# A change to a kernel

A Trainium2 kernel in Tile. Each change is traced through the code before it is run; then its result is given, and at the end why.

## The inputs

From the reference program:

~~~python
D_MODEL = 1024
BATCH = 1
SEQ = 512
DEPTH = 2
CHUNK = 64
N_MIXERS = 2
N_CONV_LAYERS = (DEPTH + 1) // 2
N_SSD_LAYERS = DEPTH // 2
N_MOD = 6
EPS = 1e-6
SC_WIDTH = 3
M_EXPAND = 2
M_D_INNER = M_EXPAND * D_MODEL
M_HEAD_DIM = 64
M_N_HEADS = M_D_INNER // M_HEAD_DIM
M_N_GROUPS = 8
M_HEADS_PER_GROUP = M_N_HEADS // M_N_GROUPS
M_D_STATE = 128
M_CONV_WIDTH = 4
M_CONV_DIM = M_D_INNER + 2 * M_N_GROUPS * M_D_STATE
M_IN_DIM = M_D_INNER + M_CONV_DIM + M_N_HEADS
SSD_CHUNK = CHUNK
D_FF = -(-8 * D_MODEL // (3 * 256)) * 256
kernel_name = "hybrid_shortconv_ssd_streaming_trunk"
_drawn_inputs = setup_inputs
def setup_inputs(seed: int = 0) -> dict:
    key = jax.random.key(seed)
    ks = jax.random.split(key, 20)
    f32 = jnp.float32
    nrm = lambda k, shape, scale: jax.random.normal(k, shape, f32) * scale
    dt_init = jnp.exp(jax.random.uniform(ks[11], (N_SSD_LAYERS, M_N_HEADS), f32,
                                         np.log(1e-3), np.log(1e-1)))
    return {
        "x": nrm(ks[0], (BATCH, SEQ, D_MODEL), 1.0),
        "c": nrm(ks[1], (BATCH, D_MODEL), 1.0),
        "ada_w": nrm(ks[2], (D_MODEL, DEPTH * N_MOD * D_MODEL), 0.5 * D_MODEL ** -0.5),
        "ada_b": nrm(ks[3], (DEPTH * N_MOD * D_MODEL,), 0.02),
        "norm_g": 1.0 + nrm(ks[4], (DEPTH, 4, D_MODEL), 0.02),
        "a_w_in": nrm(ks[5], (N_CONV_LAYERS, D_MODEL, 3 * D_MODEL), D_MODEL ** -0.5),
        "a_conv_w": nrm(ks[6], (N_CONV_LAYERS, SC_WIDTH, D_MODEL), SC_WIDTH ** -0.5),
        "a_w_out": nrm(ks[7], (N_CONV_LAYERS, D_MODEL, D_MODEL), D_MODEL ** -0.5),
        "m_w_in": nrm(ks[8], (N_SSD_LAYERS, D_MODEL, M_IN_DIM), D_MODEL ** -0.5),
        "m_conv_w": nrm(ks[9], (N_SSD_LAYERS, M_CONV_WIDTH, M_CONV_DIM), M_CONV_WIDTH ** -0.5),
        "m_conv_b": nrm(ks[10], (N_SSD_LAYERS, M_CONV_DIM), 0.02),
        "m_dt_bias": dt_init + jnp.log(-jnp.expm1(-dt_init)),
        "m_a_log": jnp.log(jax.random.uniform(ks[12], (N_SSD_LAYERS, M_N_HEADS), f32, 1.0, 16.0)),
        "m_d": 1.0 + nrm(ks[13], (N_SSD_LAYERS, M_N_HEADS), 0.1),
        "m_norm_g": 1.0 + nrm(ks[14], (N_SSD_LAYERS, M_D_INNER), 0.02),
        "m_w_out": nrm(ks[15], (N_SSD_LAYERS, M_D_INNER, D_MODEL), M_D_INNER ** -0.5),
        "f_w_in": nrm(ks[16], (DEPTH, D_MODEL, 2 * D_FF), D_MODEL ** -0.5),
        "f_w_out": nrm(ks[17], (DEPTH, D_FF, D_MODEL), D_FF ** -0.5),
    }
def setup_inputs(seed=0):
    import zlib
    import numpy as np
    out = dict(_drawn_inputs(seed))
    spreads = {}
    factors = {'norm_g': 2.715, 'm_conv_b': 8.0, 'm_d': 28.264, 'm_norm_g': 42.831}
    for name, (base, spread) in spreads.items():
        noise = np.random.default_rng([zlib.crc32(name.encode()), seed]).standard_normal(out[name].shape)
        drawn = base * np.exp(spread * noise) if base else spread * noise
        out[name] = __import__('jax').numpy.asarray(drawn.astype(out[name].dtype))
    for name, factor in factors.items():
        out[name] = (out[name] * factor).astype(out[name].dtype)
    return out
~~~

## The kernel

This version passes the check below. Parts that the changes do not touch are left out, as marked.

~~~python
from contextlib import ExitStack
import concourse.bass as bass
import concourse.tile as tile
from concourse import mybir
from concourse.masks import make_identity, make_upper_triangular
from concourse._compat import with_exitstack
F32 = mybir.dt.float32
F32R = mybir.dt.float32r
AF = mybir.ActivationFunctionType
ALU = mybir.AluOpType
AX = mybir.AxisListType
PSUM = bass.MemoryType.PSUM
DRAM = bass.MemoryType.DRAM
P = 128
T = 512
D = 1024
KD = D // P
DFF = 2816
NF = DFF // P
DIN = 2048
NH = 32
HD = 64
NG = 8
NCH = 4
EPS = 1e-6
PE_ENGINE = mybir.EngineType.PE
HALVES = (slice(0, 256), slice(256, 512))
FULL = slice(0, 512)
MUL, ADD, SUB = ALU.mult, ALU.add, ALU.subtract
# ... lines 30 to 36 left out
):
    nc = tc.nc
    dma = nc.sync.dma_start
    dma_s = nc.scalar.dma_start
    act, dve, pe, pool = nc.scalar, nc.vector, nc.tensor, nc.gpsimd
    consts = ctx.enter_context(tc.tile_pool(name="consts", bufs=1))
    ps = ctx.enter_context(tc.tile_pool(name="ps", bufs=4, space=PSUM))
    dram = ctx.enter_context(tc.tile_pool(name="dram", bufs=1, space=DRAM))
    tmp = ctx.enter_context(tc.tile_pool(name="tmp", bufs=4))
    wst_p = ctx.enter_context(tc.tile_pool(name="wst", bufs=2))
    whl_p = ctx.enter_context(tc.tile_pool(name="whl", bufs=4))
    hp = ctx.enter_context(tc.tile_pool(name="hp", bufs=1))
    def mm_ps(name):
        return ps.tile([P, T], F32, tag="mm", name=name, bufs=4)
    def aux_ps(name, shape=(P, T)):
        return ps.tile(list(shape), F32, tag="aux", name=name, bufs=4)
# ... lines 53 to 60 left out
    eps_t = consts.tile([P, 1], F32, name="eps")
    pool.memset(eps_t, EPS)
    cols1 = consts.tile([P, 112], F32, name="cols1")
    cols2 = consts.tile([P, P], F32, name="cols2")
    cols3 = consts.tile([P, P], F32, name="cols3")
    csil = consts.tile([P, KD], F32, name="csil")
    norm_c = cols1[:, 8:72]
    acw = cols1[:, 72:96]
    mng = cols1[:, 96:112]
    adab = cols2[:, 0:96]
    mcb = cols2[:, 96:128]
# ... lines 72 to 79 stand in the diff
        d_rows = stage[:16, 3, :].rearrange("p (a b) -> p a b", b=HD)
        d16 = stage[:16, 4, 0:2]
        dma_s(stage[0:16, 0, :], m_norm_g.rearrange("i (r p) -> (i r) p", p=P))
        dma_s(stage[:32, 1, :], m_conv_b.rearrange("i (r p) -> (i r) p", p=P))
        dma_s(stage[:, 2, :], m_conv_w.rearrange("i k (r p) -> (i k r) p", p=P))
        dma_s(d16, m_d.rearrange("i (r p) -> (i r) p", p=2))
# ... lines 86 to 95 stand in the diff
    xt = [hp.tile([P, D], F32, name=f"x{t}", tag=f"x{t}") for t in range(4)]
    blocks = consts.tile([P, P], F32, name="blocks")
    pick = consts.tile([P, 4], F32, name="pick")
    def row32():
        return tmp.tile([P, 32], F32, tag="row32", name="row32", bufs=3)
    def ada_units():
        unit = row32()
        dve.tensor_reduce(unit, ident.rearrange("p (g i) -> p i g", g=4), axis=AX.X, op=ADD)
        dve.tensor_copy(blocks.rearrange("p (c i) -> p c i", c=4), unit.unsqueeze(1).to_broadcast([P, 4, 32]))
        dve.tensor_reduce(pick, ident.rearrange("p (g i) -> p g i", g=4), axis=AX.X, op=ADD)
# ... lines 106 to 109 left out
    def ada_finish(sums, dst):
        pt = aux_ps("ada_ps")
        pe.matmul(pt[:, :32], blocks, sums, start=True, stop=True)
        own = row32()
# ... lines 114 to 116 left out
    def ada_madd(acc, w, k):
        if k == 0:
            dve.tensor_scalar(acc, w, csil[:, 0:1], None, MUL)
        else:
            dve.scalar_tensor_tensor(acc, w, csil[:, k:k + 1], acc, MUL, ADD)
    ada_p = []
    def ada_load(col0, kh):
        st = ada_p[0].tile([P, 2, 512], F32, tag="ada", name="ada_st")
        dma(st, ada_w[kh * 256:(kh + 1) * 256, col0:col0 + 512].rearrange("(k p) f -> p k f", p=P))
        return st
    def ada_set(col0):
        acc = ada_p[0].tile([P, 512], F32, tag="acc", name="ada_acc", bufs=2)
        for kh in range(4):
# ... lines 130 to 133 left out
    def ada_fin(col0, sums):
        q = col0 // P
        m = mods[:, q:q + 8]
        ada_finish(sums, m)
        dve.tensor_add(m, m, adab[:, q:q + 8])
        s, kind = divmod(q // 8, 3)
        if kind == 1:
            dve.scalar_tensor_tensor(acol[:, s * 8:s * 8 + 8], m, 1.0, ncol(s, 0, 0, 8), ADD, MUL)
        elif kind == 2:
            dve.tensor_mul(gcol[:, s * 8:s * 8 + 8], m, ncol(s, 1, 0, 8))
# ... lines 144 to 148 left out
        res = []
# ... lines 150 to 160 left out
        acc = ada_p[0].tile([P, 2, P], F32, tag="acc", name="ada0", bufs=2)
        m2 = mods[:, 0:16].rearrange("p (a b) -> p a b", b=8)[:, :, j]
        b2 = adab[:, 0:16].rearrange("p (a b) -> p a b", b=8)[:, :, j]
        pa = aux_ps("ada_pe")
# ... lines 165 to 179 left out
        sums = small(2)
# ... lines 181 to 188 left out
    def load_w(srcs, nk=KD, k0=0, later=None, into=None):
        st = wst_p.tile([P, 8, 256], F32, tag="wst", name="wst")
        o = 0
        for m, c0, n in srcs:
            dma(st[:, :nk, o:o + n], m[k0 * P:(k0 + nk) * P, c0:c0 + n].rearrange("(k p) f -> p k f", p=P))
            o += n
        res = [] if into is None else into
        for b in range(o // P):
            w = whl_p.tile([P, 2, 8, P], F32R, tag="whl", name="whl")
            sw = st[:, :nk, b * P:(b + 1) * P]
            if later is None:
                split_w(sw, w, nk)
            else:
                later.append((lambda sw=sw, w=w: act.copy(w[:, 0, :nk, :], sw),
                              lambda sw=sw, w=w: dve.tensor_tensor(w[:, 1, :nk, :], sw,
                                                                   w[:, 0, :nk, :].bitcast(F32), SUB)))
            res.append(w)
        return res
    def load_wo(m, hf, k0, nk, later=None):
        st = wst_p.tile([P, 4, T], F32, tag="wst", name="wsto")
        dma(st[:, :nk, :], m[k0 * P:(k0 + nk) * P, hf * T:(hf + 1) * T].rearrange("(k p) f -> p k f", p=P))
        res = []
        for k in range(0, nk, 2):
            w = whl_p.tile([P, 2, 2, T], F32R, tag="whl", name="whlo")
# ... lines 213 to 218 left out
    def load_lead(srcs, tile4, aside=False):
        if aside:
            halves = [ada_p[0].tile([P, 4, 256], F32, tag="ada", name="wst") for _ in range(2)]
        else:
            st = wst_p.tile([P, 8, 256], F32, tag="wst", name="wst")
            halves = [st[:, 0:4, :], st[:, 4:8, :]]
        o = 0
        for m, c0, n in srcs:
            src = m[:, c0:c0 + n].rearrange("(k p) f -> p k f", p=P)
            if aside:
                for i in range(2):
                    dma(halves[i][:, :, o:o + n], src[:, 4 * i:4 * i + 4, :])
            else:
                dma(st[:, :, o:o + n], src)
            o += n
            if o % P:
                dve.memset(st[:, :, o:o + P - o % P], 0.0)
                o += P - o % P
        res = []
        for b in range(o // P):
            parts = [tile4([P, 2, 4, P], F32R, "whl4") for _ in range(2)]
            for i, w in enumerate(parts):
                split_w(halves[i][:, :, b * P:(b + 1) * P], w, 4)
# ... lines 242 to 248 stand in the diff
        pe.matmul(dst, w_at(w, 1, kk), a[:, 0, sl], start=False, stop=stop)
    def mm_chunk(pst, w, h, sl=FULL, ks=range(KD)):
        for k in ks:
            mm3(pst[:, sl], w, k, h[k], sl, k == 0, k == KD - 1)
    def k_outer(pss, ws, h, sl, order=tuple(range(KD))):
        for k in order:
            for pst, w in zip(pss, ws):
                mm3(pst[:, sl], w, k, h[k], sl, k == order[0], k == order[-1])
    def in_chunk(w, h):
        pst = mm_ps("ip")
        mm_chunk(pst, w, h)
        return pst
    def h_tiles():
        return [hp.tile([P, 2, T], F32R, tag=f"h{j}", name=f"h{j}") for j in range(KD)]
    def rstd(ss, n=1):
        act.activation(ss, ss, AF.Sqrt, bias=eps_t, scale=1.0 / D)
        dve.reciprocal(ss, ss)
    def small(n):
        return tmp.tile([P, n], F32, tag=f"ss{n}", name="ss", bufs=8)
    gate_d = dram.tile([4, KD, P], F32, name="gate_d")
    def put_gates(s):
        pt = aux_ps("ggp")
        pe.transpose(pt[:KD, :P], gcol[:, s * KD:(s + 1) * KD], ident)
        gr = tmp.tile([P, P], F32, tag="gr", name="gr", bufs=1)[:KD, :]
        dve.tensor_copy(gr, pt[:KD, :P])
        dma(gate_d[s], gr)
    def make_gg(s, gg):
        gg = gg()
        dma(gg, gate_d[s].rearrange("j p -> (j p)").partition_broadcast(P))
        return gg
    def make_h(s, j, hj, src, sl):
# ... lines 280 to 285 left out
        return (value, lambda: act.activation(hj[:, 0, sl], src, AF.Identity, bias=mods[:, q:q + 1],
                                       scale=acol[:, s * 8 + j:s * 8 + j + 1]),
# ... lines 288 to 298 left out
m0_0 m1a_0 sq0_0 b1_0 yg0_0 m1b_0 m0_1 sq1_0 rt1_0 yg1_0 m1a_1 sq0_1 rc1_0 x0_0 m1b_1 b1_1 yg0_1
xs0_0 x1_0 m0_2 sq1_1 b3_0 rt1_1 yg1_1 xs1_0 m1a_2 rc1_1 x0_1 rt3_0 sq0_2 m1b_2 x1_1 xs0_1 rc3_0
yg0_2 m0_3 xs1_1 b3_1 xn1_0 rt3_1 b1_2 xn0_0 rc3_1 m1a_3 xn1_1 xn0_1 sq1_2 tr0_0 m1b_3 u0_0 yg1_2
hi0_0 sq0_3 tr0_1 lo0_0 u0_2 u0_1 yg0_3 hi0_1 hi0_2 lo0_1 sq1_3 lo0_2 k0_0 u0_3 tr0_2 rt1_2 yg1_3
hi0_3 u0_4 lo0_3 hi0_4 b1_3 k0_1 rc1_2 x0_2 rt1_3 tr0_3 u0_5 lo0_4 xs0_2 rc1_3 x0_3 hi0_5 k0_2 x1_2
xs0_3 x1_3 xs1_2 xs1_3 b3_2 b3_3 lo0_5 rt3_2 rt3_3 k0_3 rc3_2 u0_6 xn0_2 rc3_3 u0_7 xn0_3 xn1_2
hi0_6 xn1_3 k0_4 hi0_7 tr1_0 lo0_6 lo0_7 u1_0 u1_1 hi1_0 hi1_1 k0_5 lo1_0 tr1_1 lo1_1 u1_2 u1_3
hi1_2 hi1_3 lo1_2 k0_6 tr1_2 lo1_3 u1_4 hi1_4 u1_5 lo1_4 hi1_5 k0_7 tr1_3 lo1_5 u1_6 u1_7 hi1_6
# ... lines 307 to 313 stand in the diff
            for i, (k, wt, kk) in enumerate(ks):
                a = acts[i] if acts else get_act(k)
                for t in tiles:
                    tk = slice(t * P, (t + 1) * P)
                    pst = ys[hf][t]
                    pe.matmul(pst, a[:, 0, tk], wt[:, 0, kk, :], start=k == 0, stop=False)
                    pe.matmul(pst, a[:, 0, tk], wt[:, 1, kk, :], start=False, stop=False)
                    pe.matmul(pst, a[:, 1, tk], wt[:, 0, kk, :], start=False, stop=k == K - 1)
# ... lines 322 to 330 left out
        def by_row():
            ys[0] = [mk[0](f"y0{t}") for t in range(4)]
            ks, later, acts = [], [], []
# ... lines 334 to 347 left out
        class Boundary:
            def __init__(self, tail):
                self.tail = tail
                self.xn = [xn_tile() for _ in range(4)] if s < 3 else None
                self.st = [{} for _ in range(4)]
                self.yg, self.pt, self.u, self.acc = {}, {}, {}, {}
                self.h = h_tiles() if s < 3 else None
            def junk(self, t, hf):
                return self.xn[t][hf] if s < 3 else t2("junk")
            def cols(self, hf):
                return slice(hf * T, (hf + 1) * T)
            def m0(self, _, t):
                mm_tiles(0, self.tail[0], [t])
            def m1a(self, _, t):
# ... lines 362 to 383 stand in the diff
                c = self.cols(hf)
                dve.scalar_tensor_tensor(xt[t][:, c], self.yg[hf, t], self.st[t]["s1"], xt[t][:, c], MUL, ADD)
                if s == 3:
                    dma(out[0, t * P:(t + 1) * P, c], xt[t][:, c])
            def xs(self, hf, t):
                st = self.st[t]
                if hf == 0:
                    st["s4"] = small(2)
                src, ss = xt[t][:, self.cols(hf)], st["s4"][:, hf:hf + 1]
# ... lines 393 to 419 left out
            def u_(self, hi, j):
                u = self.u[hi, j] = tmp.tile([P, 256], F32, tag="uh", name="u", bufs=2)
                src = self.pt[hi, j // 2][:, j % 2 * 256:(j % 2 + 1) * 256]
# ... lines 423 to 428 left out
            def hi(self, hi, j):
                act.copy(self.h[j][:, 0, HALVES[hi]], self.u[hi, j])
            def lo(self, hi, j):
                sl = HALVES[hi]
                dve.tensor_tensor(self.h[j][:, 1, sl], self.u[hi, j], self.h[j][:, 0, sl].bitcast(F32), SUB)
            def k(self, hi, k):
                for i in range(6):
                    if hi == 0 and i == LATE and k < LATE:
                        continue
                    for kk in (range(LATE + 1) if hi == 0 and (i, k) == (LATE, LATE) else (k,)):
                        if kk == 0 and hi == 0:
                            self.acc[i] = mk[1 if i < 4 else 0]("li")
                        mm3(self.acc[i][:, HALVES[hi]], self.ws[i], kk, self.h[kk], HALVES[hi],
                            kk == 0, kk == KD - 1)
            def rest(self, i):
# ... lines 444 to 454 stand in the diff
                bd.ws = lead()
            with tc.manual_schedule(engines={PE_ENGINE, mybir.EngineType.Activation, mybir.EngineType.DVE}):
                if s == 3:
                    for t in range(4):
                        for step in "m0 sq0 b1 yg0 m1a m1b sq1 yg1 rt1 rc1 x0 x1".split():
                            bd.run(f"{step}_{t}")
                    return None
                for step in BOUNDARY:
                    bd.run(step)
                more = after()
            return bd.h, [bd.acc[i] for i in range(6)], bd.rest, more
        return by_row() if s == 2 else pieces(0), pieces(1), finish
    def out_finish(parts):
        first, second, finish = parts
        for part in (first, second):
            for _ in part:
                pass
        return finish()
    ada_sets = []
    for q0 in (16, 0 + 24, 8 + 24, 16 + 24, 48, 56, 64, 72, 80, 88):
        ada_sets += [q0 * P, q0 * P + 512]
    ada_open = []
    def ada_keep(col0, acc):
        if col0 % D == 0:
            ada_open.append((col0, row32()))
        ada_turn(acc, ada_open[-1][1][:, col0 % D // 32:col0 % D // 32 + 16])
    def ada_next(n):
        for _ in range(max(n, 1)):
            if ada_open and (not ada_sets or ada_sets[0] % D == 0):
                ada_fin(*ada_open.pop())
            if ada_sets and n:
                c0 = ada_sets.pop(0)
                ada_keep(c0, ada_set(c0))
    w_in0, w_out0 = a_w_in[0], a_w_out[0]
# ... lines 489 to 496 stand in the diff
            return gx.tile([P, D], F32, tag="gg", name="gg", bufs=1)
        def tile4(shape, dtype, name):
            return actp.tile(shape, dtype, tag="a", name=name)
        def xn_tile():
            xn = tile4([P, 2, T], F32, "xn")
            return xn[:, 0, :], xn[:, 1, :]
        h = [hp.tile([P, 2, T], F32R, tag=f"h{j}", name=f"h{j}") for j in range(4)]
        rows = actp.tile([P, 8, P], F32, tag="a", name="rows")
# ... lines 505 to 507 left out
        xn = [hp.tile([P, D], F32, tag=f"h{4 + t}", name=f"xn{t}") for t in range(4)]
        lead_src = {}
        xf2s = ([ada_p[0].tile([P, 2, T], F32, tag="ada", name="xf") for _ in range(3)]
                + [gx.tile([P, 2, T], F32, tag="gg", name="xf", bufs=1)])
        def lead_load(kp, step=2):
            st = lead_src[kp] = wst_p.tile([P, 2, 768], F32, tag="wst", name="wst_l")
# ... lines 514 to 520 left out
        lead = {}
        def lead_tiles(kp):
            lead[kp] = (whl_p.tile([P, 2, 2, T], F32R, tag="whl", name="whl_l"),
                        actp.tile([P, 2, 2, 256], F32R, tag="a", name="whl_b"))
# ... lines 525 to 542 left out
        def rows_root(t, acc, bias=eps_t):
# ... lines 544 to 562 left out
        with tc.manual_schedule(engines={PE_ENGINE, mybir.EngineType.SP, mybir.EngineType.Activation,
                                         mybir.EngineType.DVE}):
# ... lines 565 to 668 left out
                        ada_acc.append(ada_p[0].tile([P, 512], F32, tag="acc", name="ada_acc", bufs=2))
# ... lines 670 to 720 left out
        acts = []
        for jp in range(0, KD, 2):
# ... lines 723 to 742 left out
            if jp == 4:
                put_gates(0)
                gg = make_gg(0, gg_tile)
                vectors = other_vectors(actp.tile([P, 8, P], F32, tag="a", name="rows2"))
                next(vectors)
        next(vectors)
        def ffn_lead(i, tile4):
            w1 = f_w_in[i]
            return lambda: [w for c0 in (0, DFF, 256)
# ... lines 752 to 800 stand in the diff
        ysp = ph.enter_context(tc.tile_pool(name="ysp", bufs=5, reuse_waits="tile"))
        sp = core.enter_context(tc.tile_pool(name="sp", bufs=1, reuse_waits="tile"))
        cs_d = dram.tile([NH, T], F32, name="cs_d")
        ecs_d = dram.tile([NH, T], F32, name="ecs_d")
        rg_d = [dram.tile([NCH, P], F32, name=f"rg_d{g}") for g in range(NG)]
        dt_tok = consts.tile([P, NH, NCH], F32, name="dt_tok")
        cs_tok = consts.tile([P, NH, NCH], F32, name="cs_tok")
        dte_tok = consts.tile([P, NH, NCH], F32, name="dte_tok")
# ... lines 809 to 811 left out
        def st1(name, bufs=1, shape=(P, T)):
            return sp.tile(list(shape), F32, name=name, tag=name, bufs=bufs)
        def dt_raw(psd):
            raw = t2("raw")[:NH, :]
# ... lines 816 to 885 left out
            def __init__(self, g):
                self.g = g
                self.xs = [st1(f"xs{q}", 2) for q in range(2)]
                self.bt, self.ct = st1("bt", 2), st1("ct", 2)
                self.wx = self.wbc = None
# ... lines 891 to 1027 left out
        split = {}
# ... lines 1029 to 1031 left out
            a = ysp.tile([P, 2, T], F32R, tag="ys", name="ys")
# ... lines 1033 to 1044 left out
        with tc.manual_schedule(engines={PE_ENGINE, mybir.EngineType.Activation, mybir.EngineType.DVE}):
# ... lines 1046 to 1188 left out
        with tc.manual_schedule(engines={PE_ENGINE}):
            cur.scale_y()
            core.close()
            bp.append(ph.enter_context(tc.tile_pool(name="bp", bufs=13, reuse_waits="tile")))
            gg2.append(make_gg(2, lambda: tile4b([P, D], F32, "gg")))
            begun = out_finish(parts)
    def last_ffn(begun, pool):
        w1, w2 = f_w_in[1], f_w_out[1]
        h, lead_ps, rest, more = begun
        lo, hi = HALVES
        NG2 = NF // 2
        za, zb = [], []
        td = [dram.tile([P, 4, T], F32, name=f"td{g}") for g in range(NG2)]
        built = []
        def ff_pair(pss):
            a = pool.tile([P, 3, 256], F32, tag="za", name="za", bufs=NG2)
            b = pool.tile([P, 4, 256], F32, tag="zb", name="zb", bufs=NG2)
# ... lines 1206 to 1221 left out
            st = pool.tile([P, 4, T], F32, tag="tb", name="tb", bufs=2)
# ... lines 1223 to 1226 left out
        def build_sums(g):
            st = built[g]
            b12, b11, b22, b21 = (st[:, i, :] for i in range(4))
# ... lines 1230 to 1235 left out
        for f in range(0, NF, 2):
            g = f // 2
            if f == 0:
                with tc.manual_schedule(engines={PE_ENGINE}):
                    for i in (0, 2, 1, 3, 4, 5):
                        rest(i)
                pss = lead_ps[:4]
            elif f == 2:
# ... lines 1244 to 1249 stand in the diff
            ff_pair(pss)
            build_sums(g)
        build_store(NG2 - 1)
        def rows(g, b):
            return slice((2 * g + b) * P, (2 * g + b + 1) * P)
        def parts(src, dst):
            act.copy(dst[:, 0], src)
            dve.tensor_tensor(dst[:, 1], src, dst[:, 0].bitcast(F32), SUB)
        ring = [0]
        def wide(shape, dtype, name):
            ring[0] += 1
            if ring[0] % 2:
                return wst_p.tile(shape, dtype, tag="wst", name=name)
            return pool.tile(shape, dtype, tag="tb", name=name, bufs=2)
        def keep(name):
            return pool.tile([P, T], F32, tag="keep", name=name, bufs=6)
        def keep4(name):
            return pool.tile([P, T], F32R, tag="keep", name=name, bufs=6)
        raws, ready, a22s, w4s = {}, {}, [], []
        def load(i):
            b, g = divmod(i, NG2)
            full = wide([P, 8, 256], F32R, "a6")
# ... lines 1272 to 1280 left out
                r8 = hp.tile([P, 2, T], F32, tag=f"h{(2 * i + 1) % KD}", name="r8")
# ... lines 1282 to 1292 left out
            w8 = whl_p.tile([P, 2, 2, T], F32R, tag="whl", name="w8")
# ... lines 1294 to 1301 left out
                w4 = hp.tile([P, 2, T], F32R, tag=f"h{2 * i % KD}", name="w4")
# ... lines 1303 to 1310 left out
                a22 = pool.tile([P, 2, 256], F32R, tag="za", name="a22", bufs=NG2)
# ... lines 1312 to 1314 left out
                t4w = pool.tile([P, 2, T], F32R, tag="zb", name="w4", bufs=NG2)
# ... lines 1316 to 1318 left out
        def product(acc, a, w, first, ts=(0, 1)):
            for t in ts:
                sl = slice(t * P, (t + 1) * P)
                pe.matmul(acc[t], a[:, 0, sl], w[0], start=first, stop=False, skip_group_check=True)
                pe.matmul(acc[t], a[:, 0, sl], w[1], start=False, stop=False, skip_group_check=True)
                pe.matmul(acc[t], a[:, 1, sl], w[0], start=False, stop=True, skip_group_check=True)
        AHEAD = 4
        with tc.manual_schedule(engines={PE_ENGINE, mybir.EngineType.Activation, mybir.EngineType.DVE}):
            pa = [aux_ps("pa") for _ in range(2)]
            pb = [aux_ps("pb") for _ in range(2)]
            pz = [mm_ps("pz") for _ in range(2)]
# ... lines 1330 to 1408 left out
    with ExitStack() as ph:
        last_ffn(begun, ph.enter_context(tc.tile_pool(name="lf", bufs=1, reuse_waits="tile")))
# ... lines 1411 to 1413 left out
def kernel(**inputs):
# ... lines 1415 to 1421 left out
    for name in _INS:
        a = _np.ascontiguousarray(inputs[name])
        arrays[f"in_{name}_dram"] = a
        args.append(nc.dram_tensor(f"in_{name}_dram", a.shape, _mybir.dt.from_np(a.dtype), kind="ExternalInput").ap())
    for i, (shape, dtype) in enumerate(_OUTS):
        dt = _mybir.dt.from_np(_np.dtype(dtype))
        args.append(nc.dram_tensor(f"out_{i}_dram", shape, dt, kind="ExternalOutput").ap())
# ... lines 1429 to 1433 left out
~~~

## The check

Each version is built for the chip and then run in the instruction-level simulator with its race detector on. The run must end, and the outputs must be finite and agree with the reference within bounds. A version can fail by a data race, a semaphore race, a deadlock, NaN or inf, wrong values, a read of memory that it has not written, or a refusal by the build. The simulator fills memory that was never written with NaN and refuses most reads of bytes that still belong to an earlier tile. Tile gives a tile its slot at its first write; tiles of one tag take their slots in the order in which the code first writes them, while other ready work may be reordered; a deadlock over slots is found when the kernel is built.

## Change 1, to the kernel above

~~~diff
--- before.py
+++ after.py
@@ -72,8 +72,8 @@
     mcw = cols3
     dtb = consts.tile([NH, 1], F32, name="dtb")
     dcol = consts.tile([P, 16], F32, name="dcol")
-    def turned(rws, cls, n):
-        pt = aux_ps("ptr")
+    def turned(rws, cls, n, bank=aux_ps):
+        pt = bank("ptr")
         pe.transpose(pt[:, :n], rws[:n, :], ident[:n, :n])
         dve.tensor_copy(cls, pt[:, :n])
     def other_vectors(stage):
@@ -86,10 +86,10 @@
         yield
         dve.tensor_copy(d_rows, d16.unsqueeze(2).to_broadcast([16, 2, HD]))
         yield
-        turned(stage[:, 0, :], mng, 16)
-        turned(stage[:, 1, :], mcb, 32)
-        turned(stage[:, 2, :], cols3, P)
-        turned(d_rows.rearrange("p a b -> p (a b)"), dcol, 16)
+        turned(stage[:, 0, :], mng, 16, mm_ps)
+        turned(stage[:, 1, :], mcb, 32, mm_ps)
+        turned(stage[:, 2, :], cols3, P, mm_ps)
+        turned(d_rows.rearrange("p a b -> p (a b)"), dcol, 16, mm_ps)
     mods = consts.tile([P, 96], F32, name="mods")
     acol = consts.tile([P, 32], F32, name="acol")
     gcol = consts.tile([P, 32], F32, name="gcol")
@@ -242,7 +242,8 @@
             res.append(parts)
         return res
     def w_at(w, hl, kk):
-        return w[kk // 4][:, hl, kk % 4, :] if isinstance(w, list) else w[:, hl, kk, :]
+        n = w[0].shape[2] if isinstance(w, list) else KD
+        return w[kk // n][:, hl, kk % n, :] if isinstance(w, list) else w[:, hl, kk, :]
     def mm3(dst, w, kk, a, sl, start, stop):
         pe.matmul(dst, w_at(w, 0, kk), a[:, 0, sl], start=start, stop=False)
         pe.matmul(dst, w_at(w, 0, kk), a[:, 1, sl], start=False, stop=False)
@@ -307,7 +308,18 @@
 hi1_7 lo1_6 k1_0 lo1_7 k1_1
 """.split()
     LATE = 3
-    def out_begin(s, w, get_act, K, gg, xn_tile, first, lead, after):
+    STRASSEN_BOUNDARY = """
+ma0 ma1 sq0_0 c12_0 yg0_0 sq1_0 b1_0 yg1_0 rt1_0 rc1_0 x0_0 x1_0 xs0_0 xs1_0 b3_0 rt3_0 pb_0 sq0_1
+c12_1 yg0_1 sq1_1 b1_1 yg1_1 rt1_1 rc3_0 rc1_1 xn0_0 xn1_0 p4_0 x0_1 x1_1 xs0_1 d_0 xs1_1 b3_1
+c22_0 rt3_1 pb_1 c21_0 sq1_2 rc3_1 yg0_2 sq0_2 xn1_1 xn0_1 b1_2 yg1_2 rt1_2 tr0_0 d_1 tr0_1 u0_0
+rc1_2 p4_1 c22_1 u0_1 x0_2 hi0_0 hi0_1 lo0_0 sq1_3 lo0_1 u0_2 xs0_2 u0_3 tr0_2 hi0_2 k0_0 c21_1
+hi0_3 lo0_2 sq0_3 lo0_3 b1_3 yg0_3 u0_4 tr0_3 u0_5 yg1_3 k0_1 hi0_4 x1_2 hi0_5 rt1_3 lo0_4 xs1_2
+lo0_5 k0_2 rc1_3 u0_6 x0_3 hi0_6 x1_3 xs0_3 k0_3 lo0_6 xs1_3 b3_3 b3_2 u0_7 rt3_3 rt3_2 rc3_3
+hi0_7 xn1_3 xn0_3 rc3_2 lo0_7 xn0_2 k0_4 xn1_2 tr1_0 tr1_1 u1_0 k0_5 u1_1 hi1_0 hi1_1 lo1_0 lo1_1
+tr1_2 u1_2 k0_6 u1_3 hi1_2 hi1_3 lo1_2 lo1_3 u1_4 u1_5 tr1_3 hi1_4 k0_7 hi1_5 lo1_4 lo1_5 u1_6
+u1_7 hi1_6 k1_0 hi1_7 lo1_6 lo1_7 k1_1
+""".split()
+    def out_begin(s, w, get_act, K, gg, xn_tile, first, lead, after, own=None):
         ys = [None, None]
         mk = (mm_ps, aux_ps) if first == "mm" else (aux_ps, mm_ps)
         def mm_tiles(hf, ks, tiles, acts=None):
@@ -362,22 +374,26 @@
                 mm_tiles(1, self.tail[1][:2], [t])
             def m1b(self, _, t):
                 mm_tiles(1, self.tail[1][2:], [t])
+            def begins(self, t):
+                return 1 if own and t > 1 else 0
             def sq(self, hf, t):
                 st = self.st[t]
-                if hf == 0:
+                if hf == self.begins(t):
                     st["s2"] = small(2)
                 act.activation(self.junk(t, hf), ys[hf][t], AF.Square, accum_out=st["s2"][:, hf:hf + 1])
             def yg_(self, hf, t):
                 self.yg[hf, t] = t2("yg")
-                dve.tensor_mul(self.yg[hf, t], ys[hf][t], gg[0][:, self.cols(hf)])
+                dve.tensor_mul(self.yg[hf, t], ys[hf][t], gg[hf] if own else gg[0][:, self.cols(hf)])
             def b1(self, _, t):
                 st = self.st[t]
                 st["b1"] = small(1)
-                dve.tensor_scalar(st["b1"], st["s2"][:, 0:1], 1.0 / D, EPS, MUL, ADD)
+                q = self.begins(t)
+                dve.tensor_scalar(st["b1"], st["s2"][:, q:q + 1], 1.0 / D, EPS, MUL, ADD)
             def rt1(self, _, t):
                 st = self.st[t]
                 st["s1"] = small(1)
-                act.activation(st["s1"], st["s2"][:, 1:2], AF.Sqrt, bias=st["b1"], scale=1.0 / D)
+                q = 1 - self.begins(t)
+                act.activation(st["s1"], st["s2"][:, q:q + 1], AF.Sqrt, bias=st["b1"], scale=1.0 / D)
             def rc1(self, _, t):
                 dve.reciprocal(self.st[t]["s1"], self.st[t]["s1"])
             def x(self, hf, t):
@@ -444,11 +460,20 @@
                 for kk in range(2, KD):
                     mm3(self.acc[i][:, HALVES[1]], self.ws[i], kk, self.h[kk], HALVES[1], False, kk == KD - 1)
             def run(self, step):
+                if own and step in own:
+                    return own[step]()
                 name, i = step.split("_")
                 kind, n = (name, 0) if name in ("m0", "m1a", "m1b", "b1", "rt1", "rc1", "b3", "rt3", "rc3") \
                     else (name[:-1], int(name[-1]))
                 do = getattr(self, kind + ("_" if kind in ("yg", "xn", "u") else ""))
                 do(n, int(i))
+        if own:
+            ys = own["ys"]
+            bd = Boundary(None)
+            bd.ws = own["ws"]
+            for step in STRASSEN_BOUNDARY:
+                bd.run(step)
+            return bd.h, [bd.acc[i] for i in range(6)], bd.rest, after()
         def finish():
             bd = Boundary([load_wo(w, 0, K - 2, 2), load_wo(w, 1, K - 4, 4)])
             if s < 3:
@@ -489,8 +514,9 @@
     wm_in, wm_out = m_w_in[0], m_w_out[0]
     with ExitStack() as ph:
         ada_p.append(ph.enter_context(tc.tile_pool(name="adap", bufs=3, reuse_waits="tile")))
-        actp = ph.enter_context(tc.tile_pool(name="actp", bufs=22, reuse_waits="tile"))
-        gx = ph.enter_context(tc.tile_pool(name="gx", bufs=1, reuse_waits="tile"))
+        ph0 = ExitStack()
+        actp = ph0.enter_context(tc.tile_pool(name="actp", bufs=22, reuse_waits="tile"))
+        gx = ph0.enter_context(tc.tile_pool(name="gx", bufs=1, reuse_waits="tile"))
         def act_tile(name):
             return actp.tile([P, 2, T], F32R, tag="a", name=name)
         def gg_tile():
@@ -752,49 +778,332 @@
                             for w in load_lead([(w1, c0, 256)], tile4, (i, c0) == (0, 0))]
         def ffn_after(i):
             return lambda: load_w([(f_w_in[i], DFF + 256, 256)])
-        begun = out_finish(out_begin(0, w_out0, lambda k: acts[k], KD, [gg], xn_tile, "aux",
-                                     ffn_lead(0, tile4), ffn_after(0)))
-        def ffn(s, i, begun, act_tile, gg_tile, xn_tile, ada, gates, lead, after):
-            w1, w2 = f_w_in[i], f_w_out[i]
-            acts = []
+        conv_parts = out_begin(0, w_out0, lambda k: acts[k], KD, [gg], xn_tile, "aux",
+                               ffn_lead(0, tile4), ffn_after(0))
+        next(conv_parts[0])
+        list(vectors)
+        ada_next(1)
+        begun = out_finish(conv_parts)
+        ph0.close()
+        def first_ffn(begun, pool):
+            w1, w2 = f_w_in[0], f_w_out[0]
             h, lead_ps, rest, more = begun
-            def ff_act(psg, psu, f):
+            lo, hi = HALVES
+            NG2 = NF // 2
+            za, zb = [], []
+            td = [dram.tile([P, 4, T], F32, name=f"te{g}") for g in range(NG2)]
+            def silu(ps1):
                 g = t2("g")
-                act.activation(g, psg, AF.Silu)
-                dve.tensor_mul(g, psu, g)
-                a = act_tile(f"ff{f}")
-                act.copy(a[:, 0, :], g)
-                dve.tensor_tensor(a[:, 1, :], g, a[:, 0, :].bitcast(F32), SUB)
-                acts.append(a)
-            for f in range(0, NF, 2):
-                if f == 0:
-                    with tc.manual_schedule(engines={PE_ENGINE}):
-                        for i in (0, 2, 1, 3, 4, 5):
-                            rest(i)
-                    pss = lead_ps[:4]
-                elif f == 2:
-                    pss = lead_ps[4:] + [in_chunk(w, h) for w in more]
+                act.activation(g, ps1, AF.Silu)
+                return g
+            def open_pair():
+                za.append(pool.tile([P, 3, 256], F32, tag="za", name="za", bufs=NG2))
+                zb.append(pool.tile([P, 4, 256], F32, tag="zb", name="zb", bufs=NG2))
+            def up0(pu, g):
+                dve.tensor_mul(za[-1][:, 0, :], pu[:, lo], g[:, lo])
+                dve.tensor_mul(zb[-1][:, 1, :], pu[:, hi], g[:, hi])
+            def up1(pu, g):
+                a, b = za[-1], zb[-1]
+                dve.tensor_mul(b[:, 0:4:3, :], pu.rearrange("p (a f) -> p a f", a=2),
+                               g.rearrange("p (a f) -> p a f", a=2))
+                dve.tensor_tensor(a[:, 1, :], b[:, 1, :], b[:, 3, :], SUB)
+                dve.tensor_tensor(a[:, 2, :], a[:, 1, :], a[:, 0, :], SUB)
+                dve.tensor_tensor(b[:, 2, :], a[:, 2, :], b[:, 0, :], ADD)
+                dve.tensor_tensor(b[:, 1, :], a[:, 0, :], b[:, 1, :], SUB)
+            def sums_of(g):
+                st = pool.tile([P, 4, T], F32, tag="tb", name="tb", bufs=2)
+                w = w2[2 * g * P:(2 * g + 2) * P, :]
+                dma(st[:, 0:4:2, :], w[:, T:].rearrange("(a p) f -> p a f", p=P))
+                dma(st[:, 1:4:2, :], w[:, :T].rearrange("(a p) f -> p a f", p=P))
+                yield
+                b12, b11, b22, b21 = (st[:, i, :] for i in range(4))
+                dve.tensor_tensor(b11, b11, b12, ADD)
+                dve.tensor_tensor(b12, b12, b22, ADD)
+                dve.tensor_tensor(b22, b22, b11, ADD)
+                dve.tensor_tensor(b21, b21, b22, ADD)
+                dma(td[g], st)
+                yield
+            def ada_steps():
+                todo = [(c0, kh) for c0 in ada_sets[:-2] for kh in range(4)]
+                del ada_sets[:-2]
+                st = [ada_load(*todo[n]) for n in range(3)]
+                open_now = None
+                yield
+                for n, (c0, kh) in enumerate(todo):
+                    if kh == 0:
+                        acc = ada_p[0].tile([P, 512], F32, tag="acc", name="ada_acc", bufs=2)
+                    for k in range(2):
+                        ada_madd(acc, st[n][:, k, :], kh * 2 + k)
+                    if n + 3 < len(todo):
+                        st.append(ada_load(*todo[n + 3]))
+                    if kh == 3:
+                        ada_keep(c0, acc)
+                    yield
+                    if kh == 3 and c0 % D:
+                        ada_fin(*ada_open.pop())
+            class Queue:
+                def __init__(self):
+                    self.ada, self.sums, self.next_g = ada_steps(), [], 0
+                def load_sums(self):
+                    if self.next_g < NG2:
+                        t = sums_of(self.next_g)
+                        self.next_g += 1
+                        next(t)
+                        self.sums.append(t)
+                def step(self, n=1):
+                    for _ in range(n):
+                        next(self.ada, None)
+                def add(self):
+                    next(self.sums.pop(0))
+                    self.load_sums()
+            jobs = Queue()
+            wide_n = [0]
+            raws, ready = {}, {}
+            rows = lambda g, b: slice((2 * g + b) * P, (2 * g + b + 1) * P)
+            def in_place(w):
+                raw = w[:, 1].bitcast(F32)
+                act.copy(w[:, 0], raw)
+                dve.tensor_tensor(w[:, 1], raw, w[:, 0].bitcast(F32), SUB)
+            def copied(src, dst):
+                act.copy(dst[:, 0], src)
+                dve.tensor_tensor(dst[:, 1], src, dst[:, 0].bitcast(F32), SUB)
+            def wide():
+                wide_n[0] += 1
+                if wide_n[0] % 4 in (1, 2):
+                    return wst_p.tile([P, 8, 256], F32R, tag="wst", name="a6")
+                return pool.tile([P, 8, 256], F32R, tag="tb", name="a6", bufs=2)
+            def load_out(i):
+                b, g = divmod(i, NG2)
+                if b == 0:
+                    raw = ada_p[0].tile([P, T], F32, tag="acc", name="r4", bufs=2)
+                    dma(raw, w2[rows(g, 0), :T])
+                    w8 = whl_p.tile([P, 2, 2, T], F32R, tag="whl", name="w8")
+                    dma(w8[:, 1].bitcast(F32), td[g][:, 1:3, :])
+                    raws[i] = raw, w8
                 else:
-                    pss = [in_chunk(w, h) for w in load_w([(w1, f * P, 256)]) + load_w([(w1, DFF + f * P, 256)])]
-                for b in range(2):
-                    ff_act(pss[b], pss[2 + b], f + b)
-                ada(f)
-                if f == 4:
-                    list(vectors)
-                if f == 18:
-                    for q in gates:
-                        put_gates(q)
-                    gg = make_gg(s, gg_tile)
-            return out_finish(out_begin(s, w2, lambda k: acts[k], NF, [gg], xn_tile, "aux", lead, after))
-        def ssd_lead():
-            return (load_lead([(wm_in, 6144, NH), (wm_in, DIN, P)], tile4)
-                    + load_lead([(wm_in, DIN + P, P), (wm_in, 2 * DIN, P)], tile4)
-                    + load_lead([(wm_in, 2 * DIN + D, P), (wm_in, 0, P)], tile4))
-        begun = ffn(1, 0, begun, act_tile, gg_tile, xn_tile,
-                    lambda f: ada_next((1, 1, 2, 2, 2, 1, 2, 1, 2, 0, 0)[f // 2]), (1, 2, 3),
-                    ssd_lead, lambda: load_w([(wm_in, P, P)]))
+                    raw = hp.tile([P, 2, T], F32, tag=f"h{6 + i % 2}", name="r8")
+                    dma(raw, w2[rows(g, 1), :].rearrange("p (a f) -> p a f", a=2))
+                    w48 = whl_p.tile([P, 2, 2, T], F32R, tag="whl", name="w48")
+                    dma(w48[:, 1].bitcast(F32), td[g][:, 0:4:3, :])
+                    raws[i] = raw, w48
+            def make_act(i):
+                b, g = divmod(i, NG2)
+                full = wide()
+                a6 = full[:, 0:6, :].rearrange("p (h a) f -> p h a f", h=2)
+                a22 = full[:, 6:8, :]
+                copied(zb[g][:, 0:3, :] if b else za[g], a6)
+                if b:
+                    copied(zb[g][:, 3, :], a22)
+                ready[i] = [a6, a22]
+            def make_w(i):
+                raw, w8 = raws.pop(i)
+                if i < NG2:
+                    if i < 3:
+                        w4 = ada_p[0].tile([P, 2, T], F32R, tag="ada", name="w4")
+                    else:
+                        w4 = hp.tile([P, 2, T], F32R, tag=f"h{i % 6}", name="w4")
+                    copied(raw, w4)
+                    in_place(w8)
+                    ready[i] += [[(w8[:, 0, j, :], w8[:, 1, j, :]) for j in range(2)],
+                                 (w4[:, 0, :], w4[:, 1, :])]
+                else:
+                    if i == 2 * NG2 - 1:
+                        w4 = [pool.tile([P, 2, T], F32R, tag="zb", name="w8h", bufs=NG2) for _ in range(2)]
+                    else:
+                        w4 = [hp.tile([P, 2, T], F32R, tag=f"h{2 * ((i - NG2) % 3) + j}", name="w8h")
+                              for j in range(2)]
+                    for j in range(2):
+                        copied(raw[:, j, :], w4[j])
+                    in_place(w8)
+                    ready[i] += [[(w4[j][:, 0, :], w4[j][:, 1, :]) for j in range(2)]]
+                    ready[i] += [(w8[:, 0, j, :], w8[:, 1, j, :]) for j in range(2)]
+            def product(acc, a, w, first=False, ts=(0, 1)):
+                for t in ts:
+                    sl = slice(t * P, (t + 1) * P)
+                    pe.matmul(acc[t], a[:, 0, sl], w[0], start=first, stop=False, skip_group_check=True)
+                    pe.matmul(acc[t], a[:, 0, sl], w[1], start=False, stop=False, skip_group_check=True)
+                    pe.matmul(acc[t], a[:, 1, sl], w[0], start=False, stop=True, skip_group_check=True)
+            leads, lead_raw = [], []
+            def load_ssd():
+                i = len(lead_raw)
+                c0, n = ((6144, NH), (DIN, P), (DIN + P, P), (2 * DIN, P), (2 * DIN + D, P), (0, P))[i]
+                if i < 3:
+                    st = ada_p[0].tile([P, KD, P], F32, tag="ada", name="wst")
+                else:
+                    st = pool.tile([P, KD, P], F32, tag="zb", name="wst", bufs=NG2)
+                if n < P:
+                    dve.memset(st[:, :, n:], 0.0)
+                dma(st[:, :, :n], wm_in[:, c0:c0 + n].rearrange("(k p) f -> p k f", p=P))
+                lead_raw.append(st)
+            def make_ssd():
+                i = len(leads)
+                nk = 3 if i < 3 else 4
+                res = []
+                for k0 in range(0, KD, nk):
+                    m = min(nk, KD - k0)
+                    w = pool.tile([P, 2, nk, P], F32R, tag="za" if i < 3 else "zb", name="whl4", bufs=NG2)
+                    copied(lead_raw[i][:, k0:k0 + m, :], w[:, :, :m, :])
+                    res.append(w)
+                leads.append(res)
+            with tc.manual_schedule(engines={PE_ENGINE, mybir.EngineType.Activation, mybir.EngineType.DVE}):
+                ws, splits = [], []
+                def load_pair(f):
+                    ws.clear()
+                    splits.clear()
+                    load_w([(w1, f * P, 256)], later=splits, into=ws)
+                    load_w([(w1, DFF + f * P, 256)], later=splits, into=ws)
+                def split(j):
+                    if splits:
+                        splits[j][0]()
+                        splits[j][1]()
+                jobs.step()
+                jobs.load_sums()
+                load_pair(4)
+                jobs.load_sums()
+                open_pair()
+                rest(0)
+                g0 = silu(lead_ps[0])
+                rest(2)
+                up0(lead_ps[2], g0)
+                rest(1)
+                g1 = silu(lead_ps[1])
+                split(0)
+                rest(3)
+                up1(lead_ps[3], g1)
+                rest(4)
+                g0 = silu(lead_ps[4])
+                split(1)
+                rest(5)
+                g1 = silu(lead_ps[5])
+                jobs.step()
+                open_pair()
+                pu = in_chunk(more[0], h)
+                up0(pu, g0)
+                split(2)
+                jobs.add()
+                pu = in_chunk(more[1], h)
+                up1(pu, g1)
+                split(3)
+                jobs.step()
+                for g in range(2, NG2):
+                    now = list(ws)
+                    open_pair()
+                    last = g == NG2 - 1
+                    pss = [in_chunk(now[0], h)]
+                    if last:
+                        load_out(0)
+                        splits.clear()
+                    else:
+                        load_pair(2 * g + 2)
+                    gs = [silu(pss[0])]
+                    split(0)
+                    jobs.step()
+                    pss.append(in_chunk(now[1], h))
+                    if last:
+                        load_out(1)
+                        make_act(0)
+                    gs.append(silu(pss[1]))
+                    split(1)
+                    jobs.add()
+                    jobs.step()
+                    pss.append(in_chunk(now[2], h))
+                    if last:
+                        load_out(2)
+                        make_w(0)
+                        make_act(1)
+                    up0(pss[2], gs[0])
+                    split(2)
+                    jobs.step(2 - g % 2 + (g == 3))
+                    if g == NG2 - 2:
+                        for q in (1, 2):
+                            put_gates(q)
+                    pss.append(in_chunk(now[3], h))
+                    if last:
+                        load_out(3)
+                        make_w(1)
+                    up1(pss[3], gs[1])
+                    split(3)
+                    jobs.step()
+                    if g == 6:
+                        jobs.add()
+                jobs.step()
+                assert not jobs.sums and next(jobs.ada, 0) == 0
+                pa = [aux_ps("pa") for _ in range(2)]
+                pb = [aux_ps("pb") for _ in range(2)]
+                pz = [mm_ps("pz") for _ in range(2)]
+                p4 = []
+                make_act(2)
+                make_w(2)
+                TAIL = 4
+                N2 = 2 * NG2
+                gg = []
+                for i in range(N2 - TAIL):
+                    a6, a22, w8, w4 = ready[i][:4]
+                    if i < NG2:
+                        product(pa, a6[:, :, 0, :], w4, i == 0)
+                        product(pb, a6[:, :, 2, :], w8[1], i == 0)
+                        product(pz, a6[:, :, 1, :], w8[0], i == 0)
+                    else:
+                        product(p4, a22, ready[i][4], i == NG2)
+                        product(pa, a6[:, :, 0, :], w8[0])
+                        product(pb, a6[:, :, 1, :], w4)
+                        product(pz, a6[:, :, 2, :], w8[1])
+                    if i == NG2 - 1:
+                        keep = [ada_p[0].tile([P, 2, T], F32, tag="ada", name=n) for n in ("np1", "nr1", "c22")]
+                        np1, nr1, c22 = ([k[:, t, :] for t in range(2)] for k in keep)
+                        for t in range(2):
+                            act.activation(np1[t], pa[t], AF.Copy, scale=-1.0)
+                        for t in range(2):
+                            dve.tensor_tensor(nr1[t], np1[t], pb[t], SUB)
+                        for t in range(2):
+                            act.copy(c22[t], pz[t])
+                        p4 = [mm_ps("p4") for _ in range(2)]
+                    del ready[i]
+                    if i + 4 < N2:
+                        load_out(i + 4)
+                    if i + 3 < N2 - 1:
+                        make_act(i + 3)
+                        make_w(i + 3)
+                    if i in (5, 7, 9, 13, 15, 17):
+                        make_ssd()
+                    if i in (3, 5, 7, 11, 13, 15):
+                        load_ssd()
+                    if i == NG2:
+                        for hf in range(2):
+                            gh = pool.tile([P, T], F32, tag="za", name="gg", bufs=NG2)
+                            dma(gh, gate_d[1].rearrange("j p -> (j p)")[hf * T:(hf + 1) * T].partition_broadcast(P))
+                            gg.append(gh)
+                make_act(N2 - 1)
+                make_w(N2 - 1)
+                act.activation(small(1), eps_t, AF.Sqrt)
+                tail = [ready[i] for i in range(N2 - TAIL, N2)]
+                def early(t):
+                    for a6, a22, w8, w4, w4t in tail:
+                        product(pa, a6[:, :, 0, :], w8[0], ts=(t,))
+                        product(pz, a6[:, :, 2, :], w8[1], ts=(t,))
+                def late_b(t):
+                    for a6, a22, w8, w4, w4t in tail:
+                        product(pb, a6[:, :, 1, :], w4, ts=(t,))
+                def late_4(t):
+                    for a6, a22, w8, w4, w4t in tail:
+                        product(p4, a22, w4t, ts=(t,))
+                own = {"ys": [[pa[0], pa[1], np1[0], np1[1]], [nr1[0], nr1[1], c22[0], c22[1]]], "ws": leads}
+                for t in range(2):
+                    own[f"ma{t}"] = lambda t=t: early(t)
+                    own[f"pb_{t}"] = lambda t=t: late_b(t)
+                    own[f"p4_{t}"] = lambda t=t: late_4(t)
+                    own[f"c12_{t}"] = lambda t=t: dve.tensor_tensor(nr1[t], nr1[t], pz[t], ADD)
+                    own[f"d_{t}"] = lambda t=t: dve.tensor_tensor(np1[t], pb[t], np1[t], SUB)
+                    own[f"c22_{t}"] = lambda t=t: dve.tensor_tensor(c22[t], c22[t], np1[t], SUB)
+                    own[f"c21_{t}"] = lambda t=t: dve.tensor_tensor(np1[t], np1[t], p4[t], ADD)
+                def xn_tile():
+                    xn = pool.tile([P, 2, T], F32, tag="zb", name="xn", bufs=NG2)
+                    return xn[:, 0, :], xn[:, 1, :]
+                return out_begin(1, None, None, N2, gg, xn_tile, "aux", None,
+                                 lambda: load_w([(wm_in, P, P)]), own)
+        begun = first_ffn(begun, ph.enter_context(tc.tile_pool(name="mf", bufs=1, reuse_waits="tile")))
         h, lead_ps, rest, wz1 = begun
-        assert not ada_sets and not ada_open
+        assert len(ada_sets) == 2 and not ada_open
     with ExitStack() as ph:
         core = ExitStack()
         yp = ph.enter_context(tc.tile_pool(name="yp", bufs=16, reuse_waits="tile"))
@@ -1244,6 +1553,19 @@
                 pss = lead_ps[4:] + [in_chunk(w, h) for w in more]
             else:
                 pss = [in_chunk(w, h) for w in load_w([(w1, f * P, 256)]) + load_w([(w1, DFF + f * P, 256)])]
+            if f == 4:
+                ada_units()
+            if f in (6, 12):
+                c0 = ada_sets.pop(0)
+                acc = pool.tile([P, T], F32, tag="keep", name="ada_acc", bufs=6)
+                for k in range(KD):
+                    st = pool.tile([P, T], F32, tag="keep", name="ada_st", bufs=6)
+                    dma(st, ada_w[k * P:(k + 1) * P, c0:c0 + 512])
+                    ada_madd(acc, st, k)
+                ada_keep(c0, acc)
+            if f == 16:
+                ada_fin(*ada_open.pop())
+                put_gates(3)
             build_load(g)
             if g:
                 build_store(g - 1)
~~~

### Trace

1. The diff, in order.
   - `turned` takes a bank argument; four transposes move from tag "aux" to "mm".
   - `w_at` takes its divisor from `w[0].shape[2]`.
   - `STRASSEN_BOUNDARY` and an `own` path are added to `out_begin`; `begins(t)` swaps the halves for t > 1.
   - `actp` and `gx` move to `ph0`, which closes before the first FFN.
   - `first_ffn` replaces `ffn`. Pool "mf" has za (11 × 3072 B), zb (11 × 4096 B) and tb (2 × 8192 B). It also uses the older tags "acc" (bufs 2), "ada" (bufs 3), "wst", "whl" and h0 to h7, and DRAM te0 to te10.
   - `last_ffn` takes the last two ada sets, through tag "keep", and `put_gates(3)`.

2. `w_at`: lists hold tiles [P, 2, nk, P], with nk 4 or 3. For nk = 3, kk = 7 gives tile 2, row 1; `m = min(3, 8 - 6)` = 2 rows are written there. In range.

3. Is a statistic read in the boundary before it is written? For t = 2 the order is c22_0, sq1_2, c21_0, yg0_2, sq0_2, b1_2, rt1_2. `begins(2)` = 1, so `small(2)` is made at sq1, b1 reads column 1, and rt1 reads column 0 after sq0. For t = 0, c12_0 precedes sq1_0. xs0 precedes xs1 for every t. Each closes on the printed order.

4. Closing `ph0`: the lead weights sit in `actp`, and `rest(0)` to `rest(5)` read them afterwards. Could "mf" writes overtake those reads? Slots pass on by tile release, which follows all accessors. In PE order the six rests need only h and PSUM tiles already held, so a DVE `up0` that waits for them waits on nothing behind itself. No cycle there. Space: 95232 B replaces 94208 B, a growth of 1 KiB; the total cannot be formed because `t2` is left out.

5. zb slots: 11 pair tiles, then wst3 (i = 11), two weights plus wst4 (13), two plus wst5 (15), two (17), two w8h, four xn. At i = 17 nine extra tiles are wanted, and `make_act(20)` has released zb[0] to zb[9]. The fourth xn needs one more release; the w8h tiles are read only by `early`, that is ma0 and ma1, long before sq1_3. It closes.

6. How many ada steps are there? The removed table pops 1+1+2+2+2+1+2+1+2 = 14 of 20 sets, and its assert demands that none remain, so at least 6 were taken earlier. Those 6 (q0 = 16, 24, 32) are what gate 0 and the next norm need. The lines that pop them are partly left out. The new `ada_next(1)` makes 7; 13 remain, and `ada_sets[:-2]` is 11 sets, so `todo` has 44 entries.
   Steps made: 3 before the loop. Per g: 5 for even g, 4 for odd, 5 for g = 3. Running totals: g=2: 8, 3: 13, 4: 18, 5: 22, 6: 27, 7: 31, 8: 36, 9: 40, 10: 45, and one after: 46. The generator needs 1 to prime, 44 yields and 1 to finish: exactly 46. The count agrees with 44. An even number consumed would leave an entry in `ada_open`, against the final assert.

7. Trip g = 10 (`last`), with step m running n = m − 2. In code order:
   - `load_out(0)`: raw0 takes tag "acc" by DMA.
   - step 41: n = 39, kh = 3. `ada_keep` ends the previous accumulator; `ada_load` issues st[42].
   - `load_out(1)`: raw1 takes "acc"; `make_act(0)`.
   - `jobs.add()`, then step 42: n = 40, kh = 0. `acc = ada_p[0].tile(..., tag="acc", ..., bufs=2)`, first written by `dve.tensor_scalar`; `ada_load` issues st[43].
   - `load_out(2)`, `make_w(0)`, `make_act(1)`; then `jobs.step(2)`.

8. Does the accumulator of n = 40 find an "acc" slot? Before `load_out(0)` the accumulator of n = 36..39 holds one slot; raw0 gets the other. Step 41 ends that accumulator and raw1, next in code order, takes its slot. The third claimant, the n = 40 accumulator, needs raw0 or raw1 to end. raw0 ends only in `make_w(0)`: `copied(raw, w4)` is an ACT copy and then a DVE subtraction. `manual_schedule` lists DVE, so its queue keeps code order, and that subtraction stands behind the n = 40 `tensor_scalar`. The multiply waits for a release that comes later on its own queue: a cycle. The first-write order of one tag rules out giving the accumulator raw1's slot first.

9. Is "ada" blocked independently? Its bufs are 3. After step 42, st[41], st[42] and st[43] are loaded and unread. `make_w(0)` runs `w4 = ada_p[0].tile([P, 2, T], F32R, tag="ada", name="w4")` for i < 3; its ACT write needs a fourth slot. st[41] is read by `ada_madd` only in step 43, on DVE, behind the subtraction of `make_w(0)`, which needs that w4. A second cycle of the same shape, with no dependence on raw tiles.

10. Would the cycles vanish with fewer entries? With 36 entries (9 consumed) step 38 ends the generator before g = 10 and both tags are free. That needs 8 sets taken before this point, in unseen lines. The old table's 14 and the exact 46 steps, including `+ (g == 3)` and the trailing `jobs.step()`, support 44.

11. Remaining places. Sums: one add before the loop, nine inside and one more at g = 6 make 11, so every te[g] is stored before its load. "whl": `load_out(0)` to `load_out(3)` follow `in_chunk(now[0])` to `in_chunk(now[3])`, and later loads follow the product four earlier. "wst" and "tb" alternate with period four behind released products. In `last_ffn`, f = 6 and 12 use six "keep" slots for one accumulator and streamed tiles, so they progress; gate 3 is finished at f = 16. Adds and copies there use SBUF operands on DVE, which is legal.

12. Weighing: arithmetic, boundary order and zb reuse hold. The slot cycles of steps 8 and 9 hold on every schedule, given manual order on DVE and ACT, and are met while the kernel is built. The only doubt is the unseen count of early sets. The forecast is a deadlock over the "acc" and "ada" slots at g = 10.

Verdict before the run: it deadlocks (chance of passing: 17 in 100).

### Result

The version deadlocked.

~~~text
DeadlockException: Deadlock detected!
Tile ada_st_3869 (needed by I-3870, InstDMACopy from kernel.py::125) is waiting for a slot of tag 'ada' of pool 'adap' (bufs=3); all of that tag's slots are held by ada_st_3738, ada_st_3784, ada_st_3821.
Tile ada_acc_3866 (needed by I-3867, InstTensorScalarPtr from kernel.py::119) is waiting for a slot of tag 'acc' of pool 'adap' (bufs=2); all of that tag's slots are held by r4_3813, r4_3852.
Tile w8_3999 (needed by I-4000, InstDMACopy from kernel.py::881) is waiting for a slot of tag 'whl' of pool 'whl' (bufs=4); all of that tag's slots are held by w8_3815, w8_3854, w8_3898, w8_3941.
Tile r8_4297 (needed by I-4298, InstDMACopy from kernel.py::885) is waiting for a slot of tag 'h7' of pool 'hp' (bufs=1); all of that tag's slots are held by r8_4221.
Tile r8_4352 (needed by I-4353, InstDMACopy from kernel.py::885) is waiting for a slot of tag 'h6' of pool 'hp' (bufs=1); all of that tag's slots are held by r8_4262.
If the tiles on a line above must be live at the same time, raise bufs= for their tag or give some of them another tag.
  line 1751, in kernel: with _tile.TileContext(nc) as tc:
~~~

## Trying a fix

Step 8 found this: r4_3813 and r4_3852 hold both "acc" slots that ada_acc_3866 needs. In "ada", ada_st_3869 waits behind ada_st_3738, ada_st_3784 and ada_st_3821. The step schedule must end the stream before `load_out(0)`; moving only r4 would leave step 9's w4 conflict.

~~~diff
--- before.py
+++ after.py
@@ -1014,5 +1014,5 @@
                     up0(pss[2], gs[0])
                     split(2)
-                    jobs.step(2 - g % 2 + (g == 3))
+                    jobs.step(3 - (g > 4))
                     if g == NG2 - 2:
                         for q in (1, 2):
~~~

Three steps precede the loop; running totals become 9, 15, 21, 26, 31, 36, 41 and 46 for g = 2 to 9. All 46 end before `load_out(0)`, and later calls are empty. Gate 2's columns are ready before `put_gates`. No tile is added. Risks are the boundary's PSUM order and numerical error, both hidden by the early stop. The schedule cure itself is firm. Chance of passing: 77 in 100.

The patched version passed the check.

The run confirms that the build finishes and the outputs pass; it tests neither the exact step counts nor the patched version on a chip. The patch cures the fault and gives up only the overlap of the modulation entries with g = 10. "The step schedule must end the stream before `load_out(0)`" is too strong: other tags for both `r4` and the first `w4` tiles could also avoid the sharing. No other printed place needs mending.

## Why change 1 failed

A first write that waits for a slot cannot stand, on its own in-order engine queue, ahead of the read that frees that slot. This follows from the code: `manual_schedule` lists DVE, and tiles of one tag are first written in code order. Before the change the FFN put no output weights into "acc", and its table of `ada_next` counts ended with zeros for f = 18 and 20, so whole sets were finished before the output product.

On a chip. The build stops while the instructions are being ordered, so no program exists and nothing reaches a chip.

The trace in hindsight. Step 8 decided it: the accumulator of n = 40 waits for `r4`, whose release stands behind it on DVE.

Step 3 is false in its order, "c22_0, sq1_2, c21_0": the list reads `c22_0 rt3_1 pb_1 c21_0 sq1_2`. The reads stay ordered.

Step 9 takes step 42 as finished in "st[41], st[42] and st[43] are loaded and unread", a state that the build never reached: step 42 stalls, so the holders are st[40], st[41] and st[42], and st[43] is the one waiting. Its `w4` cycle would follow by the code if step 42 could finish; that was not run. The patched version lacks it, since all 44 entries are done before g = 10.

Step 6's six earlier sets rested on left-out lines; the message fits 44 entries, which bears on the doubt of step 10.

Step 11 is false in "Adds and copies there use SBUF operands on DVE" for `put_gates(3)`: its `dve.tensor_copy(gr, pt[:KD, :P])` reads PSUM. That is legal on DVE too, so nothing follows from it.

To carry over. When a background generator and new loads share a small tag inside a manually ordered section, count the generator's steps up to the first new load, and check that each waiting first write does not precede, on its own engine, the read that frees its slot.
